# A change to a kernel

A Trainium2 kernel in raw Bass. Each change is traced through the code before it is run; then its result is given, and at the end why.

## The inputs

From the reference program:

~~~python
D_MODEL = 1024
BATCH = 1
SEQ = 2048
DEPTH = 1
D_MIX = D_MODEL
D_MLSTM = D_MIX // 2
N_MLSTM_HEADS = 4
MLSTM_HEAD_DIM = D_MLSTM // N_MLSTM_HEADS
D_CONV = D_MIX - D_MLSTM
CONV_WIDTH = 3
CHUNK = 64
FORGET_BIAS_LO = 3.0
FORGET_BIAS_HI = 6.0
N_GROUPS = 4
EXPERTS_PER_GROUP = 8
N_EXPERTS = N_GROUPS * EXPERTS_PER_GROUP
TOP_K = 2
D_FF_EXPERT = D_MODEL // 2
MOE_BLOCK = 128
RMS_EPS = 1e-6
F_OFF = 4 * D_MLSTM + N_MLSTM_HEADS
D_PROJ = 4 * D_MLSTM + 2 * N_MLSTM_HEADS + 3 * D_CONV
SPLIT_POINTS = (
    D_MLSTM,
    2 * D_MLSTM,
    3 * D_MLSTM,
    4 * D_MLSTM,
    4 * D_MLSTM + N_MLSTM_HEADS,
    4 * D_MLSTM + 2 * N_MLSTM_HEADS,
    4 * D_MLSTM + 2 * N_MLSTM_HEADS + D_CONV,
    4 * D_MLSTM + 2 * N_MLSTM_HEADS + 2 * D_CONV,
)
kernel_name = "hymba_mlstm_shortconv_hmoe_block"
_drawn_inputs = setup_inputs
def setup_inputs(seed: int = 0) -> dict:
    key = jax.random.key(seed)
    ks = jax.random.split(key, 16)
    nrm = jax.random.normal
    x = nrm(ks[0], (BATCH, SEQ, D_MODEL), jnp.float32)
    norm_mix = 1.0 + 0.02 * nrm(ks[1], (DEPTH, D_MODEL), jnp.float32)
    w_in = nrm(ks[2], (DEPTH, D_MODEL, D_PROJ), jnp.float32) * (D_MODEL ** -0.5)
    b_in = 0.01 * nrm(ks[3], (DEPTH, D_PROJ), jnp.float32)
    b_in = b_in.at[:, F_OFF:F_OFF + N_MLSTM_HEADS].add(
        jnp.linspace(FORGET_BIAS_LO, FORGET_BIAS_HI, N_MLSTM_HEADS, dtype=jnp.float32))
    conv_w = nrm(ks[4], (DEPTH, CONV_WIDTH, D_CONV), jnp.float32) * (CONV_WIDTH ** -0.5)
    w_out = nrm(ks[5], (DEPTH, D_MIX, D_MODEL), jnp.float32) * (D_MIX ** -0.5)
    norm_ffn = 1.0 + 0.02 * nrm(ks[6], (DEPTH, D_MODEL), jnp.float32)
    w_group = nrm(ks[7], (DEPTH, D_MODEL, N_GROUPS), jnp.float32) * (D_MODEL ** -0.5)
    b_group = 0.01 * nrm(ks[8], (DEPTH, N_GROUPS), jnp.float32)
    w_expert = nrm(ks[9], (DEPTH, D_MODEL, N_EXPERTS), jnp.float32) * (D_MODEL ** -0.5)
    b_expert = 0.01 * nrm(ks[10], (DEPTH, N_EXPERTS), jnp.float32)
    w_gate = nrm(ks[11], (DEPTH, N_EXPERTS, D_MODEL, D_FF_EXPERT), jnp.float32) * (D_MODEL ** -0.5)
    w_up = nrm(ks[12], (DEPTH, N_EXPERTS, D_MODEL, D_FF_EXPERT), jnp.float32) * (D_MODEL ** -0.5)
    w_down = nrm(ks[13], (DEPTH, N_EXPERTS, D_FF_EXPERT, D_MODEL), jnp.float32) * (D_FF_EXPERT ** -0.5)
    norm_final = 1.0 + 0.02 * nrm(ks[14], (D_MODEL,), jnp.float32)
    return {
        'x': x, 'norm_mix': norm_mix, 'w_in': w_in, 'b_in': b_in, 'conv_w': conv_w,
        'w_out': w_out, 'norm_ffn': norm_ffn, 'w_group': w_group, 'b_group': b_group,
        'w_expert': w_expert, 'b_expert': b_expert, 'w_gate': w_gate, 'w_up': w_up,
        'w_down': w_down, 'norm_final': norm_final,
    }
def setup_inputs(seed=0):
    import zlib
    import numpy as np
    out = dict(_drawn_inputs(seed))
    spreads = {}
    factors = {'b_group': 6.146, 'b_expert': 4.629, 'norm_final': 8.26, 'norm_ffn': 2.729}
    for name, (base, spread) in spreads.items():
        noise = np.random.default_rng([zlib.crc32(name.encode()), seed]).standard_normal(out[name].shape)
        drawn = base * np.exp(spread * noise) if base else spread * noise
        out[name] = jnp.asarray(drawn.astype(out[name].dtype))
    for name, factor in factors.items():
        out[name] = (out[name] * factor).astype(out[name].dtype)
    return out
~~~

## The kernel

This version passes the check below. Parts that the changes do not touch are left out, as marked.

~~~python
import math
from contextlib import ExitStack
import concourse.bass as bass
from concourse import mybir
P = 128
F32 = mybir.dt.float32
I32 = mybir.dt.int32
ALU = mybir.AluOpType
ACT = mybir.ActivationFunctionType
AX = mybir.AxisListType
H = 4
CW = 3
NG, EG = 4, 8
CAP = 160
EPS = 1e-6
NEG = -1e30
def build(nc, x, xT_d, w_slots, channel_d, bias_d, w_out, w_router, late_d, gfin_d, w_gu, w_dn, out):
    _, S, D = x.shape
    NE, FF = w_gu.shape[0], w_dn.shape[1] * 256
    DM = D // 2
    DH = DM // H
    KT = D // P
    NTILE = S // P
    CT = 4
    TB = CT * P
    NB = S // TB
# ... lines 27 to 30 left out
    WC = 256
    WG = WC + 2 * H
# ... lines 33 to 39 left out
    R1 = CAP - P
    TQ = P // R1
    TC = D // TQ
    NR = NG + NE
# ... lines 44 to 47 left out
    hn2_d = nc.dram_tensor("hn2_rows", (S, D), F32, kind="Internal").ap()
# ... lines 49 to 53 left out
    with ExitStack() as ctx:
        sems = {}
        def S_(name):
            if name not in sems:
                sems[name] = ctx.enter_context(nc.semaphore(name))
            return sems[name]
        def sb(name, shape, dt=F32):
            return ctx.enter_context(nc.sbuf_tensor(name, shape, dt))
        PROJ = ctx.enter_context(nc.psum_tensor("ps_proj", [P, 2, 512], F32))
        SC = ctx.enter_context(nc.psum_tensor("ps_scores", [P, 512], F32))
        RB = ctx.enter_context(nc.psum_tensor("ps_rows", [P, 512], F32))
        NUM = ctx.enter_context(nc.psum_tensor("ps_num", [P, 2, 512], F32))
        STA = ctx.enter_context(nc.psum_tensor("ps_state", [P, 2, 512], F32))
# ... lines 67 to 78 left out
        gffn, brt = late[:, 0:D], late[:, D:D + NR]
        wrt = sb("wrt", [P, KT, NR])
# ... lines 81 to 84 left out
        ones = sb("ones", [P, P])
        cmask = sb("cmask", [H, TB])
        ww = [sb(f"ww{i}", [P, KT * WG]) for i in range(2)]
# ... lines 88 to 91 left out
        st2 = sb("st2", [P, 2, 2])
        hnT = sb("hnT", [P, KT, TB])
# ... lines 94 to 100 left out
        uu = sb("uu", [P, MT, TB + 2])
        zz = sb("zz", [P, TB])
        rdiag = zz[:].rearrange("p (t c) -> p t c", c=P)
        yT = sb("yT", [P, KT, TB])
# ... lines 105 to 115 left out
        xres = [sb(f"xres{i}", [P, D]) for i in range(2)]
        x2_pair = sb("x2", [P, 2, D])
        x2 = [x2_pair[:, i, :] for i in range(2)]
        hn2 = [sb(f"hn2_{i}", [P, D]) for i in range(2)]
        rows = [buf[0:H, j * TB:(j + 1) * TB] for buf in (*x2, *hn2) for j in range(2)]
# ... lines 121 to 126 stand in the diff
        wdh = [og[:].rearrange("p t c -> p (t c)"), vx[:].rearrange("p t h e -> p (t h e)")[:, 0:2 * D]]
        wd = [wdh[f // 2][:, (f % 2) * D:(f % 2 + 1) * D] for f in range(FT)]
        assert D == 2 * FF and FT == 4
# ... lines 130 to 135 left out
        idx_x2, idx_out = [sb(f"idx_{i}", [P, NE], I32) for i in ("x2", "out")]
        idx4_x2, idx4_out = [sb(f"idx4_{i}", [P, NE], I32) for i in ("x2", "out")]
# ... lines 138 to 141 left out
        SLOTS = P + TQ * R1
# ... lines 143 to 148 left out
        before = sb("before", [P, CT + 1, NE])
        tab = sb("tab", [2 * NE, CAP])
        tab4 = sb("tab4", [2 * NE, P])
# ... lines 152 to 211 left out
        KH, TH = KT // 2, TB // 2
        SPLIT = ["q", "q", "k", "k", "cc", "cx", "cb", "cc", "cx", "cb"]
        NS, RUN = len(SPLIT), 4
# ... lines 215 to 230 left out
        RQ = len(rounds)
# ... lines 232 to 263 left out
        xraw = wo[:].rearrange("p k n -> p (k n)")[:, 0:KT * TB].rearrange("p (k t) -> p k t", t=TB)
        FIRST_BANK = [PROJ[:, 0, :], PROJ[:, 1, :], NUM[:, 0, :], NUM[:, 1, :],
                      STA[:, 0, :], STA[:, 1, :], PROJ[:, 0, :], PROJ[:, 1, :]]
        XRAW_LOADED = ["xraw_loaded0", "xT_loaded0", "xraw_loaded1", "xT_loaded1"]
# ... lines 268 to 272 left out
        def wsum(s, i, first=False):
            at = 4 if s == 0 and not first else s % 2 if s < RUN else 2 + s % 2
# ... lines 275 to 285 left out
        def out_read(b, p, name):
            return b * NOR + p * len(OUT_READS) + out_read_no[name]
# ... lines 288 to 335 left out
        def own_instruction(eng):
            eng.sem_inc(S_("waits_done"), 1)
        block = ctx.enter_context(nc.Block())
        @block.sync
        def _(sp):
            def load_x(b, t):
                row = (b * CT + t) * P
                if not isinstance(b, int):
                    row = nc.s_assert_within(row, TB, S - P)
                sp.dma_start(xin[t][:], xd[bass.ds(row, P)]).then_inc(S_(f"x_loaded{t}"), 16)
            def load_xT(b, half):
                col = b * TB
                if not isinstance(b, int):
                    col = nc.s_assert_within(col, TB, S - TB)
                src = xT_d[4 * half * P:4 * (half + 1) * P, bass.ds(col, TB)]
                sp.dma_start(hnT[:, 4 * half:4 * half + 4, :], src.rearrange("(k p) t -> p k t", p=P)
                             ).then_inc(S_(f"xT_loaded{half}"), 16)
            def load_xres(b, t):
                sp.dma_start(xres[t % 2][:], xd[bass.ds((b * CT + t) * P, P)]).then_inc(
                    S_(f"xres_loaded{t % 2}"), 16)
            def load_w(n):
                w = KT * (WG if n == OG else WC)
                sp.dma_start(ww[n % 2][:, 0:w], w_slots[n, :, 0:w]).then_inc(S_(f"w_loaded{n % 2}"), 16)
            def load_xraw(j):
# ... lines 360 to 382 stand in the diff
            load_x(0, 2)
            load_x(0, 3)
            load_w(5)
            sp.dma_start(bias[:], bias_d.partition_broadcast(P)).then_inc(S_("biases_loaded"), 16)
            with sp.Fori(0, NB) as b:
                with sp.If(b < 1):
                    for n in range(4):
# ... lines 390 to 394 left out
                        if n == 1:
# ... lines 396 to 400 left out
                            sp.dma_start(wrt[:], w_router.rearrange("p (k n) -> p k n", k=KT)
# ... lines 402 to 442 left out
                sp.dma_start(vflat[:, 0:KH * 512], wt_d[2]).then_inc(S_("w_out_sum_loaded4"), 16)
# ... lines 444 to 456 left out
                for t in range(2, CT):
                    sp.wait_ge(S_("out_read"), out_read(b, 0, "c11"))
                    own_instruction(sp)
                    sp.wait_ge(S_("residual_added"), b * 6 + (1 if t == 2 else 3))
# ... lines 461 to 481 left out
            sp.wait_ge(S_("logits_emptied"), NTILE)
# ... lines 483 to 499 left out
        def _(pe):
# ... lines 501 to 508 left out
            def round_(b, r):
                bank, parts, _ = rounds[r]
                if r < 2:
                    if b > 0:
                        pe.wait_ge(S_("out_read"), out_read(b - 1, 1, ("c11", "c12")[r]))
                    else:
                        pe.wait_ge(S_("bank_emptied"), 3 + r)
                elif RQ <= r < RQ + 2:
                    pe.wait_ge(S_("v_read"), v_read(b, ("c11", "c12")[r - RQ]))
# ... lines 518 to 521 left out
            def part(b, s, i, place, new):
# ... lines 523 to 535 left out
                for k in range(KH):
                    if s == 0 and i in (1, 2):
                        pe.wait_ge(S_("hnT_ready"), b * KT + KH * (i - 1) + k + 1)
# ... lines 539 to 541 left out
            def out_part(b, p, i, place, new):
# ... lines 543 to 547 left out
                if p == 1 and i in (1, 7, 6, 5):
                    pe.wait_ge(S_("out_read"), out_read(b, 0, {1: "c11", 7: "u3", 6: "c12", 5: "c21"}[i]))
                if i in (2, 3, 4):
                    pe.wait_ge(S_("out_read"), out_read(b, p, {2: "p1", 3: "u2", 4: "u4"}[i]))
# ... lines 552 to 576 left out
            def v_part(b, i):
# ... lines 578 to 585 left out
                if i in (2, 3, 4):
                    pe.wait_ge(S_("v_read"), v_read(b, {2: "p1", 3: "u2", 4: "c22"}[i]))
                x_ = {1: hnT[:, 0:KH, 0:TH], 2: hnT[:, KH:KT, 0:TH], 3: hnT[:, KH:KT, TH:TB],
                      4: xsum[3], 5: xsum[0], 6: xsum[1], 7: xsum[2]}[i]
                w_ = v_place(i).rearrange("p (k c) -> p k c", c=WC)
                for m in range(2):
                    for k in range(KH):
                        mm = pe.matmul(V_BANK[i][:, m * WC:(m + 1) * WC], x_[:, k, m * P:(m + 1) * P], w_[:, k, :],
                                       start=(i not in (2, 4) and m == 0 and k == 0), stop=(k == KH - 1),
                                       skip_group_check=True)
                mm.then_inc(S_("v_part_done"), 1)
            def norm_rows(b):
                pe.wait_ge(S_("rdiag_ready"), b + 1)
                pe.matmul(RB[:], ones[:], zz[:], start=True, stop=True
                          ).then_inc(S_("norm_rows_done"), 1)
            pe.sem_inc(S_("hn2T_done"), 2)
            pe.sem_inc(S_("logits_done"), 1)
            def first_gates():
                for k in range(KT):
# ... lines 605 to 612 stand in the diff
                        mm = pe.matmul(FIRST_BANK[t][:, 0:WC], xraw[:, k, t * P:(t + 1) * P], slot_weights(4, k, 0, WC),
                                       start=(k == 0), stop=(k == KT - 1))
                        if k == KT - 1:
                            mm.then_inc(S_("proj_done"), 1)
                w_here(0, 5)
                for t in range(CT):
                    if t >= 2:
                        pe.wait_ge(S_("bank_emptied"), t - 1)
                    for k in range(KT):
                        mm = pe.matmul(FIRST_BANK[CT + t][:, 0:WG], xraw[:, k, t * P:(t + 1) * P],
                                       slot_weights(5, k, 0, WG), start=(k == 0), stop=(k == KT - 1))
                    mm.then_inc(S_("proj_done"), 1)
# ... lines 625 to 635 stand in the diff
                for half in range(2):
                    for i in range(4):
# ... lines 638 to 649 stand in the diff
                pe.wait_ge(S_("mask_ready"), r)
                pe.matmul(SC[:, 0:CT * NE], upper[:], picks[:, 384:384 + CT * NE], start=True, stop=False)
                pe.matmul(SC[:, 0:CT * NE], ones[:], before[:, 0:CT].rearrange("p t e -> p (t e)"), start=False,
                          stop=True).then_inc(S_("ranks_done"), 1)
            def route_table(r):
                pe.wait_ge(S_("hot_ready"), r)
                for i in range(JT):
                    mm = pe.matmul(RB[0:2 * NE, 0:CAP], tok_w[:, i * 2 * NE:(i + 1) * 2 * NE],
                                   hot[i // CT][:, i % CT, :], start=(i == 0), stop=(i == JT - 1))
                mm.then_inc(S_("table_done"), 1)
            def half_ranks(i):
                pe.wait_ge(S_("mask_ready"), NB + i)
                pe.matmul(RB[:, 0:TL * NE], upper[:], picks[:, 384:384 + TL * NE], start=True, stop=False)
                pe.matmul(RB[:, 0:TL * NE], ones[:], before[:, i * TL:(i + 1) * TL].rearrange("p t e -> p (t e)"),
# ... lines 664 to 675 left out
            for b in range(NB):
# ... lines 677 to 695 left out
                pe.wait_ge(S_("table_added"), b)
# ... lines 697 to 719 left out
                for c in range(CT):
# ... lines 721 to 742 left out
                    if c == 0:
                        pe.wait_ge(S_("hn2T_ready"), b * 2 * CT)
# ... lines 745 to 769 left out
                for p in range(2):
                    if p == 1 and b < NB - 1:
                        norm_rows(b + 1)
                    for i, bank, new in OUT_PARTS:
                        out_part(b, p, i, OUT_BANK[bank], new)
                        if p == 1 and i == 1:
                            router_turn(b, 0)
                        if p == 1 and i == 7:
                            router_logits(b * CT, 0)
                        if p == 1 and i == 6:
                            router_turn(b, 1)
                        if p == 1 and i == 2:
# ... lines 782 to 790 stand in the diff
            pe.matmul(SC[:, 2 * NE:4 * NE], tab4[:], ident[0:2 * NE, 0:2 * NE], start=False, stop=False,
                      skip_group_check=True)
            half_table(0)
            half_ranks(1)
            pe.wait_ge(S_("logits_emptied"), NTILE)
            pe.matmul(STA[:, 0, 0:NE], ones[:], before[:, CT, :], start=True, stop=True)
            half_table(1).then_inc(S_("table_turned"), 1)
            GU = [PROJ[:, 0, :], PROJ[:, 1, :], SC[:], RB[:]]
            YM = [STA[:, 1, :], NUM[:, 0, :]]
            YT = NUM[:, 1, 0:TC]
            def x_transposes(k, emptied_items):
# ... lines 802 to 808 left out
                if kind(k) == "S":
# ... lines 810 to 832 left out
            def down(k, turned):
                small = kind(k) == "S"
                for half in range(2):
                    if half == 1:
                        pe.wait_ge(S_("xT_ready"), parts_before(turned))
# ... lines 838 to 862 left out
            with pe.Fori(0, OVG) as g:
                with pe.If(g * OVS < n):
# ... lines 865 to 870 left out
        def _(act):
# ... lines 872 to 874 left out
                    act.activation(xin[t][:], xin[t][:], ACT.Square, accum_out=ssx[:, 0, t:t + 1]
                                   ).then_inc(S_("ss_ready"), 1)
# ... lines 877 to 886 stand in the diff
                ex = picks[:, 0:(NG + 1) * tiles]
                act.wait_ge(S_("route_exp_in"), r)
                act.activation(ex, ex, ACT.Exp).then_inc(S_("route_exp"), 1)
            with act.Fori(0, NB) as b:
                with act.If(b > 0):
                    router_act(b * CT - 1)
                    route_exp(b, CT)
                def exp_o(s):
                    for t in range(CT):
                        sm, k_, per = emptied(number[("o", (s, t))])
                        act.wait_ge(sm, b * per + k_)
                        half = og[:, t, s * WC:(s + 1) * WC]
# ... lines 899 to 902 left out
                with act.If(b < 1):
# ... lines 904 to 912 left out
                act.activation(rows[4][:, :], RB[0:H, :], ACT.Abs).then_inc(S_("soft_step"), 1)
# ... lines 914 to 953 left out
                def squares_of(t):
                    g = b * CT + t
                    act.wait_ge(S_("out_read"), x2_whole(b, t))
                    own_instruction(act)
                    act.dma_start(x2_d[bass.ds(g * P, P)], x2[t % 2][:]).then_inc(S_(f"x2_stored{t % 2}"), 16)
# ... lines 959 to 965 left out
                def store_rows(t):
                    g = b * CT + t
                    act.wait_ge(S_("hn2_ready"), g + 1)
                    act.dma_start(hn2_d[bass.ds(g * P, P)], hn2[t % 2][:]).then_inc(S_(f"hn2_stored{t % 2}"), 16)
                squares_of(0)
                squares_of(1)
                store_rows(0)
                router_act(b * CT)
                store_rows(1)
                router_act(b * CT + 1)
                squares_of(2)
                with act.If(b > NB - 2):
                    route_exp(NB, TL)
                    router_act(NTILE - 2)
                    own_instruction(act)
                squares_of(3)
                store_rows(2)
                with act.If(b < NB - 1):
# ... lines 984 to 993 stand in the diff
                    act.activation(xT[:, 4 * half:4 * half + 4, 0:P], NUM[:, half, :].rearrange("p (k t) -> p k t", k=4),
                                   ACT.Copy).then_inc(S_("xT_ready"), 1)
                if kind(k) == "S":
                    return
                act.wait_ge(S_("xT_done"), parts_before(k) + 3)
                act.activation(xT[:, :, P:CAP].rearrange("p (j c) i -> p j c i", j=TQ),
                               STA[:, 0, 0:TC].rearrange("p (c j i) -> p j c i", j=TQ, i=R1),
                               ACT.Copy).then_inc(S_("xT_ready"), 1)
            def silu(k):
                n_ = columns[kind(k)]
                for half in range(2):
# ... lines 1005 to 1008 left out
                    for m in (2 * half, 2 * half + 1):
                        src = [PROJ[:, 0, :], PROJ[:, 1, :], SC[:], RB[:]][m]
# ... lines 1011 to 1030 left out
            with act.Fori(0, OVG) as g:
                with act.If(g * OVS < n):
# ... lines 1033 to 1035 left out
                        silu(i)
                        row_squares(i)
        @block.gpsimd
# ... lines 1039 to 1048 stand in the diff
            pool.memset(vx[:, :, :, DH:E1], 1.0).then_inc(m, 1)
            pool.memset(mp[:], 0.0).then_inc(m, 1)
            pool.memset(mhalf[:], -0.5).then_inc(m, 1)
# ... lines 1052 to 1063 left out
            for tile, step, base in ((order, -1, EG), (eidx, 1, 0), (ksteps, CAP, 0), (item_n, 1, 0), (slot_no[:, 0:CAP], 1, 0)):
                pool.iota(tile[:, :], pattern=[[step, tile.shape[1]]], base=base, channel_multiplier=0,
                          allow_small_or_imprecise_dtypes=True).then_inc(rc, 1)
            for j in range(1, TQ):
# ... lines 1068 to 1081 left out
            pool.memset(tab[:], 0.0).then_inc(rc, 1)
            pool.memset(before[:], 0.0).then_inc(rc, 1)
            pool.memset(over_pad, 0.0).then_inc(rc, 1)
            pool.wait_ge(rc, 13 + TQ)
            pool.iota(over_pad[:, :, 0:1], pattern=[[1, CAP], [0, 1]], base=S, channel_multiplier=0,
                      allow_small_or_imprecise_dtypes=True).then_inc(rc, 1)
            for j in range(TQ):
                pool.wait_ge(rc, 14 + TQ + j)
                pool.memset(jcol[j * R1:(j + 1) * R1], j).then_inc(rc, 1)
            pool.wait_ge(rc, NRC - 1)
            pool.memset(kept_first[:, 0:1], -64.0 * 2 * S).then_inc(rc, 1)
# ... lines 1093 to 1102 left out
            def weight_sums(b, s):
# ... lines 1104 to 1115 left out
                elif s == RUN:
                    pool.wait_ge(S_("out_read"), b * NOR)
# ... lines 1118 to 1125 left out
                at = (b * NS + s) * 4
                pool.tensor_tensor(wsum(s, 1, first), a21, a22, ALU.add).then_inc(ready, 1)
                pool.wait_ge(ready, at + 1)
# ... lines 1129 to 1131 left out
                pool.wait_ge(ready, at + 2)
                own_instruction(pool)
                pool.tensor_tensor(wsum(s, 4, first), a12, wsum(s, 2, first), ALU.subtract).then_inc(ready, 1)
            def w_out_sums(step):
# ... lines 1136 to 1165 left out
                for j in range(2):
                    store(2, j, xres[j][:])
            def load_w_v():
                for t_, n, kh in ((hn2[0], 7, 0), (hn2[1], 7, 1), (xres[0], 6, 0), (xres[1], 6, 1)):
                    pool.dma_start(t_[:], w_slots[n, :, kh * VQ:(kh + 1) * VQ]).then_inc(S_("w_v_loaded"), 16)
            def w_v_sums():
                a11, a12, a21, a22 = [t_[:] for t_ in (xres[0], xres[1], hn2[0], hn2[1])]
# ... lines 1173 to 1180 left out
                pool.tensor_tensor(a11, a22, a11, ALU.subtract).then_inc(made, 1)
                pool.wait_ge(made, 3)
                pool.dma_start(wv_d[1], a11).then_inc(kept, 16)
# ... lines 1184 to 1189 stand in the diff
            load_w_v()
            weight_sums(0, 0)
            with pool.Fori(0, NB) as b:
                for s in range(1, RUN):
                    weight_sums(b, s)
                    if s == 1:
                        with pool.If(b < 1):
                            w_v_sums()
                            own_instruction(pool)
                    if s == 2:
                        with pool.If(b < 1):
                            w_out_sums(0)
                            own_instruction(pool)
                    if s == 3:
                        with pool.If(b < 1):
# ... lines 1205 to 1209 left out
                with pool.If(b < 1):
# ... lines 1211 to 1213 left out
                    weight_sums(b, s)
                with pool.If(b < NB - 1):
                    weight_sums(b + 1, 0)
# ... lines 1217 to 1222 stand in the diff
                                       ALU.add).then_inc(S_("ms2_ready"), 1)
                    pool.wait_ge(S_("ms2_ready"), g + 1)
                    if t >= 2:
                        pool.wait_ge(S_("hn2_ready"), g - 1)
                    else:
                        pool.wait_ge(S_("hn2_ready"), b * CT)
                    pool.tensor_tensor(st2[:, t % 2, 1:2], st2[:, t % 2, 0:1], mhalf[:], ALU.pow
                                       ).then_inc(S_("rs2_ready"), 1)
            pool.wait_ge(S_("over_cleared"), 16)
            for i in range(2):
                pool.wait_ge(S_(f"hn2_stored{i}"), 16 * NTILE // 2)
                pool.wait_ge(S_(f"x2_stored{i}"), 16 * NTILE // 2)
            def gather(k, col, turned, tail_after=None):
                pool.wait_ge(S_("xT_done"), parts_before(turned))
                own_instruction(pool)
                pool.indirect_dma_start(xg[:], None, hn2_d, bass.IndirectOffsetOnAxis(ap=idx[:, col:col + 1], axis=0),
                                        bounds_check=S - 1, oob_is_err=False
                                        ).then_inc(S_("x_gathered"), 16)
                if kind(k) == "S":
# ... lines 1242 to 1331 left out
            with pool.Fori(0, OVG) as g:
                with pool.If(g * OVS < n):
                    with pool.Fori(0, OVS) as j:
# ... lines 1335 to 1341 left out
                        pool.dma_start(over_l[:, 0, :], over_d[bass.ds(o * CAP, P)]).then_inc(S_("over_loaded"), 16)
# ... lines 1343 to 1345 left out
                        pool.wait_ge(S_("over_loaded"), 16 * (TQ + 1) * (o + 1))
# ... lines 1347 to 1357 left out
                        pool.tensor_scalar(over_l[:, 1, 0:1], over_l[:, 1, 0:1], float(TQ), None, ALU.mult).then_inc(st, 1)
# ... lines 1359 to 1378 left out
        def _(dve):
# ... lines 1380 to 1384 left out
            def norm_scaled(b, half):
                dve.wait_ge(S_("norm_rows_done"), b + 1)
                dve.wait_ge(S_(f"xT_loaded{half}"), 16 * (b + 1))
                for k in range(4 * half, 4 * half + 4):
                    dve.scalar_tensor_tensor(out=hnT[:, k, :], in0=hnT[:, k, :], scalar=gmix[:, k:k + 1], in1=RB[:],
                                             op0=ALU.mult, op1=ALU.mult).then_inc(S_("hnT_ready"), 1)
            def gate_first(n):
# ... lines 1392 to 1394 left out
                if s == 1:
                    dve.scalar_tensor_tensor(out=gt[:, t, :], in0=ps[:, WC:WG], scalar=r_, in1=bgt, op0=ALU.mult,
                                             op1=ALU.add).then_inc(S_("gates_ready"), 1)
                dve.scalar_tensor_tensor(out=og[:, t, s * WC:(s + 1) * WC], in0=ps[:, 0:WC], scalar=r_,
                                         in1=bvo[:, 1, s * WC:(s + 1) * WC], op0=ALU.mult, op1=ALU.add
# ... lines 1400 to 1410 stand in the diff
            norm_diagonals(0)
            dve.wait_ge(S_("biases_loaded"), 16)
# ... lines 1413 to 1416 left out
            for k in range(KT):
                dve.tensor_tensor(hnT[:, k, :], xraw[:, k, :], RB[:], ALU.mult).then_inc(S_("hnT_ready"), 1)
            def x_sums(b, which):
                b11, b12 = hnT[:, 0:KH, 0:TH], hnT[:, 0:KH, TH:TB]
                b21, b22 = hnT[:, KH:KT, 0:TH], hnT[:, KH:KT, TH:TB]
# ... lines 1422 to 1439 left out
            def logits(g, t):
                dve.wait_ge(S_("logits_done"), g + 2)
                dve.wait_ge(S_("rs2_ready"), g + 2)
# ... lines 1443 to 1456 left out
            class Route:
# ... lines 1458 to 1518 left out
                def counts(self):
                    if self.t0 == 0:
                        self.then(dve.tensor_copy(before[:, 0], before[:, CT]))
                    for t in range(self.T):
                        at = self.t0 + t
# ... lines 1524 to 1564 left out
            def route_added(r):
                dve.wait_ge(S_("table_done"), r)
                dve.tensor_tensor(tab[:], tab[:], RB[0:2 * NE, 0:CAP], ALU.add).then_inc(S_("table_added"), 1)
# ... lines 1568 to 1583 left out
            with dve.Fori(0, NB) as b:
# ... lines 1585 to 1588 left out
                def sums(r):
# ... lines 1590 to 1593 left out
                    for s, name, h in reads:
                        ps = PROJ[:, bank, h * TH:(h + 1) * TH]
                        b0, b1 = part_bias(s, 0), part_bias(s, 1)
                        c11, c12, c21, c22 = [target(s, m, t) for m in range(2) for t in range(2)]
# ... lines 1598 to 1606 left out
                        if name == "u4":
                            dve.wait_ge(Q, summed(b, s, "u2"))
                            dve.tensor_tensor(c12, ps, c21, ALU.add).then_inc(Q, 1)
                        if name == "c11":
                            dve.tensor_scalar(c11, ps, b0, None, ALU.add).then_inc(Q, 1)
                        if name == "c22":
                            dve.wait_ge(Q, summed(b, s, "u4"))
# ... lines 1614 to 1620 left out
                        if name == "c21":
                            if (s, "u3") in sum_no:
                                dve.wait_ge(Q, summed(b, s, "u3"))
# ... lines 1624 to 1675 left out
                def v_reads(names):
                    c11, c12, c21, c22 = [vx[:, 2 * t:2 * t + 2, 2 * ch:2 * ch + 2, 0:DH] for ch in range(2)
# ... lines 1678 to 1683 left out
                    for name in names:
# ... lines 1685 to 1696 left out
                        if name == "u4":
                            dve.tensor_tensor(c12, ps, c21, ALU.add).then_inc(R, 1)
                        if name == "c22":
                            dve.tensor_tensor(c22, ps, c12, ALU.add).then_inc(R, 1)
                        if name == "c12":
                            dve.tensor_tensor(c12, ps, c12, ALU.add).then_inc(R, 1)
                        if name == "c21":
                            dve.tensor_tensor(c21, ps, c21, ALU.add).then_inc(R, 1)
                        if name == "d22":
                            dve.tensor_tensor(c22, c22, rise, ALU.add).then_inc(R, 1)
# ... lines 1707 to 1755 left out
                dve.tensor_tensor(rows[4][:, :].rearrange("h (c t) -> h c t", c=CT),
                                  rows[2][:, :].rearrange("h (c t) -> h c t", c=CT),
                                  r_end.broadcast_to([H, CT, P]), ALU.add).then_inc(S_("rows_w_ready"), 1)
# ... lines 1759 to 1770 left out
                dve.tensor_copy(cols[:], STA[:, 0, 0:5 * CT * H]).then_inc(S_("cols_ready"), 1)
                dve.wait_ge(S_("cols_ready"), b + 1)
                dve.tensor_copy(uu[:, :, 0:2], uu[:, :, TB:TB + 2]).then_inc(S_("halo_ready"), 1)
                dve.wait_ge(S_("halo_ready"), b + 1)
                EM, DC = 2 * CT * H, 3 * CT * H
                def gate_u(m):
                    s = RUN + 1 + 3 * (m // 2)
                    dve.wait_ge(S_("sums_out"), summed(b, s, "c21" if m % 2 else "c12"))
                    dve.tensor_tensor(uu[:, m, 2:TB + 2], uu[:, m, 2:TB + 2], cc[:, m % 2, :], ALU.mult
                                      ).then_inc(S_("u_ready"), 1)
                def taps(m):
# ... lines 1782 to 1785 left out
                    dve.tensor_scalar(y, uu[:, m, 0:TB], cwc[:, 0, m:m + 1], None, ALU.mult).then_inc(z, 1)
# ... lines 1787 to 1790 left out
                def gated(m):
# ... lines 1792 to 1794 left out
                    dve.wait_ge(S_("sums_out"), summed(b, s, "c21" if m % 2 else "c12"))
                    dve.tensor_tensor(y, y, cc[:, m % 2, :], ALU.mult).then_inc(S_("conv_ready"), 1)
                def ysums(p, which):
                    tA, tB = slice(2 * p * P, (2 * p + 1) * P), slice((2 * p + 1) * P, (2 * p + 2) * P)
                    a11, a12, a21, a22 = yT[:, 0:KH, tA], yT[:, KH:KT, tA], yT[:, 0:KH, tB], yT[:, KH:KT, tB]
                    ready, at = S_("ysum_ready"), b * 8 + p * 4
                    for i in which:
# ... lines 1802 to 1805 left out
                        if i == 2:
                            dve.wait_ge(ready, at + 2)
                            dve.tensor_tensor(ysum(p, 2), ysum(p, 1), a11, ALU.subtract).then_inc(ready, 1)
                        if i == 4:
                            dve.wait_ge(ready, at + 3)
                            dve.tensor_tensor(ysum(p, 4), a12, ysum(p, 2), ALU.subtract).then_inc(ready, 1)
                sums(RQ)
                for c in range(CT):
# ... lines 1814 to 1826 left out
                    at = RQ + 1 + 5 * c
# ... lines 1828 to 1893 left out
                def out_reads(p, names):
                    c11, c12, c21, c22 = [x2[m][:, h * 512:(h + 1) * 512] for m in range(2) for h in range(2)]
                    r11, r12, r21, r22 = [xres[m][:, h * 512:(h + 1) * 512] for m in range(2) for h in range(2)]
# ... lines 1897 to 1899 left out
                    for name in names:
                        if name in ("p1", "u2"):
                            m = 0 if name == "p1" else 1
                            g = b * CT + 2 * p + m
                            if p == 1:
# ... lines 1905 to 1908 left out
                                dve.wait_ge(S_("hn2_ready"), b * CT + m + 1)
                            else:
# ... lines 1911 to 1914 left out
                                dve.wait_ge(S_("hn2_ready"), b * CT)
                            own_instruction(dve)
                        if name in ("c11", "r12", "r21"):
                            m = 1 if name == "r21" else 0
                            dve.wait_ge(S_(f"xres_loaded{m}"), 16 * (2 * b + p + 1))
# ... lines 1920 to 1925 left out
                        if name in reads:
                            dve.wait_ge(Q, out_read(b, p, reads[name]))
                        if name in ("r12", "r21", "r22"):
                            dve.wait_ge(Q, out_read(b, p, "u3"))
                        if name in ("c12", "c21"):
                            dve.wait_ge(A, b * 6 + p * 3 + (1 if name == "c12" else 3))
# ... lines 1932 to 1937 left out
                        if name == "u4":
                            dve.tensor_tensor(c12, ps, c21, ALU.add).then_inc(Q, 1)
                        if name == "c22":
                            dve.tensor_tensor(c22, ps, c12, ALU.add).then_inc(Q, 1)
                        if name == "u3":
                            dve.tensor_tensor(c21, ps, c21, ALU.add).then_inc(Q, 1)
                        if name == "r12":
                            dve.tensor_tensor(c12, c12, r12, ALU.add).then_inc(A, 1)
                        if name == "r21":
                            dve.tensor_tensor(c21, c21, r21, ALU.add).then_inc(A, 1)
                        if name == "r22":
                            dve.tensor_tensor(c22, c22, r22, ALU.add).then_inc(A, 1)
                        if name == "c12":
                            dve.tensor_tensor(c12, ps, c12, ALU.add).then_inc(Q, 1)
                        if name == "c21":
                            dve.tensor_tensor(c21, ps, c21, ALU.add).then_inc(Q, 1)
                def normed_rows(t):
                    g = b * CT + t
                    if t >= 2:
                        dve.wait_ge(S_(f"hn2_stored{t % 2}"), 16 * (2 * b + 1))
                        own_instruction(dve)
                    dve.wait_ge(S_("rs2_ready"), g + 2)
                    own_instruction(dve)
                    dve.scalar_tensor_tensor(out=hn2[t % 2][:], in0=x2[t % 2][:], scalar=st2[:, t % 2, 1:2],
                                             in1=gffn, op0=ALU.mult, op1=ALU.mult).then_inc(S_("hn2_ready"), 1)
                early = Route(NB, 0, TL, 0, [hot_half[0][:, j] for j in range(2)], RB)
# ... lines 1964 to 1968 left out
                out_reads(0, ("p1",))
# ... lines 1970 to 1973 left out
                out_reads(0, ("u2", "c11", "u4", "c22", "u3", "r12", "r21", "r22"))
                with dve.If(b < NB - 1):
                    norm_diagonals(b + 1)
                    own_instruction(dve)
# ... lines 1978 to 1983 stand in the diff
                    own_instruction(dve)
                logits(b * CT, 0)
                with dve.If(b < NB - 1):
                    norm_scaled(b + 1, 1)
                    own_instruction(dve)
                out_reads(1, ("u2",))
                with dve.If(b < NB - 1):
                    x_sums(b + 1, (1,))
                    own_instruction(dve)
                out_reads(1, ("c11",))
                logits(b * CT + 1, 1)
                with dve.If(b < NB - 1):
                    x_sums(b + 1, (3,))
                    own_instruction(dve)
                with dve.If(b > NB - 2):
# ... lines 1999 to 2005 stand in the diff
                    early.counts()
                    own_instruction(dve)
                out_reads(1, ("c21",))
                normed_rows(2)
                with dve.If(b > NB - 2):
                    early.weights()
                    early.rows_token()
                    early.rows_weight()
# ... lines 2014 to 2025 stand in the diff
            last.groups(NTILE)
            last.first()
# ... lines 2028 to 2030 left out
            last.rows_token()
            last.weights()
# ... lines 2033 to 2038 stand in the diff
                at[0] += 1
                ins.then_inc(it, 1)
                dve.wait_ge(it, at[0])
# ... lines 2042 to 2050 left out
            def decoded(rows_, code, n_, pad_, after):
                above = prod3.rearrange("p r e -> p (r e)")[:, 0:n_ * EG].rearrange("p (r g) -> p r g", g=EG)
                then(dve.tensor_tensor(above, code.unsqueeze(2).broadcast_to([P, n_, EG]),
                                       code8[:].unsqueeze(1).broadcast_to([P, n_, EG]), ALU.is_gt))
# ... lines 2055 to 2193 left out
            def rows_finished(k, col):
# ... lines 2195 to 2226 left out
                dve.tensor_reduce(parts[:, TQ:TQ + 1], parts[:, 0:TQ], AX.X, ALU.add).then_inc(ts, 1)
# ... lines 2228 to 2237 left out
            dve.wait_ge(S_("gfin_loaded"), 16 * (1 + TQ))
# ... lines 2239 to 2254 left out
def _packed(i):
    import numpy as np
    P = 128
# ... lines 2258 to 2270 left out
    w_slots = np.zeros((len(cols), P, d // P * (wc + h2)), np.float32)
# ... lines 2272 to 2302 left out
~~~

## The check

Each version is built for the chip and then run in the instruction-level simulator with its race detector on. The run must end, and the outputs must be finite and agree with the reference within bounds. A version can fail by a data race, a semaphore race, a deadlock, NaN or inf, wrong values, a read of memory that it has not written, or a refusal by the build. The simulator fills memory that was never written with NaN and refuses most reads of bytes that still belong to an earlier tile. The race detector takes semaphore waits and drains, with what follows from them, as order. Queue order serves between TensorE's matmuls and transposes, except in the row-tile case below; on another engine it does not order a compute instruction's write after an earlier compute instruction's read, whatever the distance. It also counts as data races, when nothing orders them, two engines on one PSUM bank and 32-partition quadrant, reads included; two matmuls from different row tiles of one tiling mode into one bank and quadrant; and two Pool instructions in which different Q7 cores both read or both write the same 16 partitions, the cores being counted from each operand's start partition. A wait on an engine's compute instruction covers its earlier compute instructions. Most reads of SBUF or PSUM bytes last written under another tensor's name are refused, padding included.

## Change 1, to the kernel above

~~~diff
--- before.py
+++ after.py
@@ -121,6 +121,7 @@
         rows[2] = rows[7]
         row3 = x2_pair[:].rearrange("p i (h t) -> p (i h) t", t=TB)
         hn2T = sb("hn2T", [P, KT, P])
+        hn2T_last = hnT[:].rearrange("p k t -> p (k t)")[:, 0:KT * P].rearrange("p (k t) -> p k t", t=P)
         lg = sb("lg", [P, CT, NR])
         NWS = KT // 2
         wgu = [wo[:, 2 * j:2 * j + 2, :].rearrange("p a n -> p (a n)") for j in range(NWS)]
@@ -360,23 +361,18 @@
                 src = xT_d[2 * j * P:2 * (j + 1) * P, 0:TB]
                 sp.dma_start(xraw[:, 2 * j:2 * j + 2, :], src.rearrange("(k p) t -> p k t", p=P)
                              ).then_inc(S_(XRAW_LOADED[j]), 16)
-            def load_first_x(k):
-                sp.dma_start(xraw[:, k, :], xT_d[k * P:(k + 1) * P, 0:TB]
-                             ).then_inc(S_(XRAW_LOADED[0] if k else "x_first_loaded"), 16)
-            def load_first_w(k0, k1, name):
-                at = slice(k0 * WC, k1 * WC)
-                sp.dma_start(ww[0][:, at], w_slots[4, :, at]).then_inc(S_(name), 16)
+            def load_first_w(half):
+                at = slice(half * KH * WC, (half + 1) * KH * WC)
+                sp.dma_start(ww[0][:, at], w_slots[4, :, at]).then_inc(S_("w_loaded0" if half else "w_first_loaded"), 16)
             def load_v(b, i):
                 src = {1: w_slots[6, :, 0:VQ], 2: w_slots[6, :, VQ:2 * VQ], 4: w_slots[7, :, VQ:2 * VQ],
                        5: wv_d[0], 6: wv_d[1], 7: wv_d[2], 3: wv_d[3]}[i]
                 sp.dma_start(v_place(i), src).then_inc(v_loaded(0, i)[0], 16)
-            load_first_x(0)
-            load_first_w(0, 1, "w_first_loaded")
-            load_first_x(1)
-            load_first_w(1, KH, "w_second_loaded")
+            load_xraw(0)
+            load_first_w(0)
             load_xraw(1)
-            load_first_w(KH, KT, "w_loaded0")
             load_x(0, 0)
+            load_first_w(1)
             load_xraw(2)
             load_x(0, 1)
             load_xraw(3)
@@ -605,8 +601,6 @@
                     pe.wait_ge(S_("xg_ready"), k + 1)
                     if k == 0:
                         pe.wait_ge(S_("w_first_loaded"), 16)
-                    if k == 1:
-                        pe.wait_ge(S_("w_second_loaded"), 16)
                     if k == KH:
                         w_here(0, 4)
                     for t in range(CT):
@@ -625,11 +619,6 @@
                     if t == 0:
                         pe.wait_ge(S_("masks_ready"), 1)
                         norm_rows(0)
-            def warm_up(n):
-                pe.wait_ge(S_("mask_step"), 1)
-                for i in range(n):
-                    pe.matmul(RB[:, 0:P], ones[:], ones[:], start=True, stop=True)
-            warm_up(7)
             first_gates()
             def router_turn(b, t):
                 pe.wait_ge(S_("out_read"), x2_whole(b, t))
@@ -638,12 +627,12 @@
                         k = 4 * half + i
                         mm = pe.transpose(NUM[:, half, i * P:(i + 1) * P], x2[t % 2][:, k * P:(k + 1) * P], ident[:])
                     mm.then_inc(S_("hn2T_done"), 1)
-            def router_logits(g, t):
+            def router_logits(g, t, turned=hn2T):
                 pe.wait_ge(S_("wrt_ready"), 1)
                 pe.wait_ge(S_("hn2T_ready"), 2 * g + 2)
                 pe.wait_ge(S_("logits_emptied"), g)
                 for k in range(KT):
-                    mm = pe.matmul(STA[:, 0, 0:NR], hn2T[:, k, :], wrt[:, k, :], start=(k == 0),
+                    mm = pe.matmul(STA[:, 0, 0:NR], turned[:, k, :], wrt[:, k, :], start=(k == 0),
                                    stop=(k == KT - 1))
                 mm.then_inc(S_("logits_done"), 1)
             def route_ranks(r):
@@ -782,9 +771,10 @@
                             router_logits(b * CT + 1, 1)
             router_turn(NB - 1, CT - 2)
             half_ranks(0)
+            pe.wait_ge(S_("hn2T_ready"), 2 * (NTILE - 2) + 2)
+            router_turn(NB - 1, CT - 1)
             router_logits(NTILE - 2, CT - 2)
-            router_turn(NB - 1, CT - 1)
-            router_logits(NTILE - 1, CT - 1)
+            router_logits(NTILE - 1, CT - 1, hn2T_last)
             pe.wait_ge(S_("table_added"), NB)
             pe.matmul(SC[:, 0:2 * NE], tab[:, 0:P], ident[0:2 * NE, 0:2 * NE], start=True, stop=False,
                       skip_group_check=True)
@@ -877,10 +867,10 @@
             act.dma_start(by_channel[:], channel_d).then_inc(S_("by_channel_loaded"), 16)
             norm_squares(0)
             act.wait_ge(S_("by_channel_loaded"), 16)
-            def router_act(g):
+            def router_act(g, to=hn2T):
                 act.wait_ge(S_("hn2T_done"), 2 * g + 4)
                 for half in range(2):
-                    act.activation(hn2T[:, 4 * half:4 * half + 4, :],
+                    act.activation(to[:, 4 * half:4 * half + 4, :],
                                    NUM[:, half, :].rearrange("p (k t) -> p k t", k=4),
                                    ACT.Copy).then_inc(S_("hn2T_ready"), 1)
             def route_exp(r, tiles):
@@ -984,10 +974,13 @@
                     router_act(b * CT + 2)
                     own_instruction(act)
                 with act.If(b > NB - 2):
-                    router_act(NTILE - 1)
+                    router_act(NTILE - 1, hn2T_last)
                     own_instruction(act)
-                store_rows(3)
+                with act.If(b < NB - 1):
+                    store_rows(3)
             route_exp(NB + 1, TL)
+            act.wait_ge(S_("hn2_ready"), NTILE)
+            act.dma_start(hn2_d[S - P:S], hn2[1][:]).then_inc(S_("hn2_stored1"), 16)
             def x_turned(k):
                 for half in range(2):
                     act.wait_ge(S_("xT_done"), parts_before(k) + half + 1)
@@ -1039,10 +1032,10 @@
         def _(pool):
             pool.sem_inc(S_("rs2_ready"), 1)
             m = S_("mask_step")
-            pool.memset(ones[:], 1.0).then_inc(m, 1)
             pool.memset(ident[:], 0.0).then_inc(m, 1)
             pool.memset(cneg[:], 0.0).then_inc(m, 1)
             pool.memset(upper[:], 1.0).then_inc(m, 1)
+            pool.memset(ones[:], 1.0).then_inc(m, 1)
             pool.memset(cmask[:], 1.0).then_inc(m, 1)
             pool.memset(uu[:], 0.0).then_inc(m, 1)
             pool.memset(cst[:], 0.0).then_inc(m, 1)
@@ -1184,6 +1177,15 @@
                 pool.tensor_tensor(a12, a12, a11, ALU.subtract).then_inc(made, 1)
                 pool.wait_ge(made, 4)
                 pool.dma_start(wv_d[3], a12).then_inc(kept, 16)
+            def last_residuals():
+                b = NB - 1
+                for m, n, read in ((0, 1, "c22"), (1, 0, "u3"), (1, 1, "u3")):
+                    pool.wait_ge(S_(f"xres_loaded{m}"), 16 * 2 * (b + 1))
+                    pool.wait_ge(S_("out_read"), out_read(b, 1, "u3"))
+                    own_instruction(pool)
+                    half = slice(n * 512, (n + 1) * 512)
+                    pool.tensor_tensor(x2[m][:, half], x2[m][:, half], xres[m][:, half], ALU.add
+                                       ).then_inc(S_("residual_added"), 1)
             def clear_over_slots():
                 pool.dma_start(over_d[0:OVMAX * CAP].rearrange("(k s) o -> k (s o)", k=OVMAX),
                                over_pad.rearrange("k s o -> k (s o)")).then_inc(S_("over_cleared"), 16)
@@ -1217,6 +1219,9 @@
                     norm_scales(b + 1)
                 for t in range(CT):
                     g = b * CT + t
+                    if t == 2:
+                        with pool.If(b > NB - 2):
+                            last_residuals()
                     pool.wait_ge(S_("ss2_ready"), g + 1)
                     own_instruction(pool)
                     pool.tensor_scalar(st2[:, t % 2, 0:1], st1[:, t % 2, 3:4], 1.0 / D, EPS, ALU.mult,
@@ -1400,11 +1405,8 @@
                                          ).then_inc(S_("bank_emptied"), 1)
             dve.wait_ge(S_("by_channel_loaded"), 16)
             for j in range(4):
+                dve.wait_ge(S_(XRAW_LOADED[j]), 16)
                 for k in (2 * j, 2 * j + 1):
-                    if k == 0:
-                        dve.wait_ge(S_("x_first_loaded"), 16)
-                    else:
-                        dve.wait_ge(S_(XRAW_LOADED[j]), 16)
                     dve.tensor_scalar(xraw[:, k, :], xraw[:, k, :], gmix[:, k:k + 1], None, ALU.mult
                                       ).then_inc(S_("xg_ready"), 1)
             dve.wait_ge(S_("masks_ready"), 1)
@@ -1978,6 +1980,12 @@
                 out_reads(0, ("c12", "c21"))
                 normed_rows(0)
                 normed_rows(1)
+                with dve.If(b > NB - 2):
+                    dve.wait_ge(S_("table_added"), NB - 1)
+                    dve.tensor_copy(tab4[:].rearrange("n (j i) -> n j i", j=TQ),
+                                    tab[:, P:CAP].unsqueeze(1).broadcast_to([2 * NE, TQ, R1])
+                                    ).then_inc(S_("table_added"), 1)
+                    own_instruction(dve)
                 out_reads(1, ("p1",))
                 with dve.If(b < NB - 1):
                     norm_scaled(b + 1, 0)
@@ -1999,7 +2007,11 @@
                     early.groups(NTILE - TL)
                     early.first()
                     own_instruction(dve)
-                out_reads(1, ("u4", "c22", "u3", "r12", "r21", "r22", "c12"))
+                out_reads(1, ("u4", "c22", "u3"))
+                with dve.If(b < NB - 1):
+                    out_reads(1, ("r12", "r21", "r22"))
+                    own_instruction(dve)
+                out_reads(1, ("c12",))
                 with dve.If(b > NB - 2):
                     early.second()
                     early.masks()
@@ -2014,12 +2026,10 @@
                     logits(NTILE - 2, CT - 2)
                     early.place()
                     early.one_hot()
-                    dve.wait_ge(S_("table_added"), NB - 1)
-                    dve.tensor_copy(tab4[:].rearrange("n (j i) -> n j i", j=TQ),
-                                    tab[:, P:CAP].unsqueeze(1).broadcast_to([2 * NE, TQ, R1])
-                                    ).then_inc(S_("table_added"), 1)
                     own_instruction(dve)
-                normed_rows(3)
+                with dve.If(b < NB - 1):
+                    normed_rows(3)
+                    own_instruction(dve)
             logits(NTILE - 1, CT - 1)
             dve.sem_inc(rt, NSTEP - early.n)
             last = Route(NB, TL, TL, 2 * TL, [hot_half[1][:, j] for j in range(2)], RB)
@@ -2033,6 +2043,10 @@
             last.rows_weight()
             last.place()
             last.one_hot()
+            dve.wait_ge(S_("hn2_stored1"), 16 * (2 * (NB - 1) + 1))
+            dve.wait_ge(S_("rs2_ready"), NTILE + 1)
+            dve.scalar_tensor_tensor(out=hn2[1][:], in0=x2[1], scalar=st2[:, 1, 1:2], in1=gffn, op0=ALU.mult,
+                                     op1=ALU.mult).then_inc(S_("hn2_ready"), 1)
             it = S_("item_step")
             at = [0]
             def then(ins):
~~~

### Trace

1. The hunks in order.
- `hn2T_last`: a view of the first KT*P = 1024 columns of `hnT`.
- sync: first x and weight loads become coarser; `x_first_loaded` and `w_second_loaded` go.
- PE: the `w_second_loaded` wait and `warm_up(7)` into RB go; `router_logits` takes an operand; the tail turns tile NTILE-1 before the logits of NTILE-2.
- ACT: `router_act` takes a target; the last `store_rows(3)` moves behind `route_exp(NB + 1, TL)`.
- Pool: the `ones` memset moves to fourth; `last_residuals` adds xres into x2 in the last block.
- DVE: the xraw waits become uniform; the `tab4` copy moves up; r12, r21, r22 are skipped in the last block; the last `normed_rows(3)` moves behind `last.one_hot()`.

2. First loads. `load_xraw(0)` raises `xraw_loaded0` by 16, and DVE waits 16 before k=0 and k=1. `load_first_w(0)` writes columns 0 to KH*WC and raises `w_first_loaded`; PE waits it at k=0, covering k=0..3. `load_first_w(1)` raises `w_loaded0` by 16 once, as the old third piece did, so `w_here(0, 4)` at k=KH sees the same count. Each consumer still waits for its bytes.

3. `ones` and `warm_up`. The only printed PE wait on `mask_step` went with `warm_up`. With ident, cneg and upper each one place earlier, a hidden wait naming their old places is only stricter than needed. `ones` now lands at count 4. Its first printed PE reader is `norm_rows(0)`, behind `masks_ready`. The lines that raise `masks_ready` are left out; nothing printed reads `ones` sooner.

4. Does the tail on PE overwrite NUM while ACT reads it? `hn2T_done` starts at 2 and rises 2 per tile, so `router_act(g)` waits 2g+4 rightly. `router_act(NTILE-2)` brings `hn2T_ready` to 2(NTILE-2)+2, exactly the new PE wait before `router_turn(NB - 1, CT - 1)`. NUM is therefore read out before it is rewritten. ACT's last copy may run beside PE's logits of NTILE-2, but writes `hnT` while those read `hn2T`. `router_logits(NTILE-1)` waits 2(NTILE-1)+2, after both halves of `hn2T_last`.

5. Is `hnT` still in use when ACT writes it? Its last printed readers are the PE parts of block NB-1 and DVE's `x_sums`, feeding those parts. The turn that raises `hn2T_done` to 2(NTILE-1)+4 comes later in PE order, and a wait on it covers the earlier matmuls. `norm_scaled(b+1)` is skipped at b=NB-1. The view keeps the tensor name `hnT`, so the name rule is met.

6. Could the new order on PE hang? The turn of NTILE-1 waits `x2_whole(b,3)`, which needs DVE's c21. DVE issues c21 before `logits(NTILE - 2, CT - 2)`, so it does not need those logits first. The extra `hn2T_ready` wait needs ACT's `router_act(NTILE-2)`, issued before `squares_of(3)`; its own wait is for the turn of CT-2, already issued, and ACT's `squares_of(2)` and `route_exp(NB, TL)` ahead of it need DVE's c12 and `early.second()`, which DVE issues before c21. No cycle appears.

7. `last_residuals`, b=NB-1. DVE has issued p1, u2, c11, u4, c22, u3; Pool waits `out_read(b, 1, "u3")` and xres at 16*2*NB, which equals DVE's former 16*(2b+p+1). DVE's reads and writes of c12, c21, c22 through u3 are then done. Pool raises `residual_added` to 6b+4, 6b+5, 6b+6. DVE's c12 waits 6b+4, c21 waits 6b+6, so r22 has landed before c21 as well. Sync waits only 6b+1 and 6b+3 on this semaphore, both from DVE at p=0; Pool's u3 wait stands after those increments. The three adds touch distinct halves in SBUF, start at partition 0, and are legal on Pool.

8. Pool position. The call stands at t=2, before `ss2_ready` of that tile, which itself needs c12 and so r12. Scales of tiles 0 and 1 were issued already, so DVE's `normed_rows(0)` and `(1)` were served. No circle.

9. `tab4` copied early: is table NB-1 added by then? The DVE line calling `route_added` is left out. PE, however, waits `table_added >= b` before its c loop and thus before OUT_PARTS; DVE's out_reads need those parts. So `table_added` is NB-1 by DVE's earlier work, and the moved copy is not before its source. It raises NB, the value PE's tail waits for; the other printed PE waits name smaller values.

10. The late row. DVE waits `hn2_stored1 >= 16*(2*(NB-1)+1)`: two stores a block make this the store of tile 1 of the last block. `rs2_ready >= NTILE+1` is 1 plus NTILE scales. It then raises `hn2_ready` to NTILE. Pool's t=3 wait is `hn2_ready >= NTILE-2`, met by tile 1, so the delay blocks nothing there. ACT's store waits NTILE and adds the last 16, totalling 16*NTILE/2, which Pool's gathers wait for. The rows land before any gather. `last` needs ACT only up to `route_exp(NB+1)`, which precedes the store, so DVE and ACT do not wait crosswise.

11. Could x2[1], gffn or hn2[1] be overwritten in the longer interval? Formerly `logits_emptied >= NTILE`, awaited by sync, also implied that `normed_rows(3)` had finished, as it stood earlier on DVE; it no longer does. Sync's loads after that wait are left out, as are the placements of Route's buffers and of gfin. If one landed on `late`, `x2` or `hn2`, it would race. Printed names give wgu on `wo` and wd on `og` and `vx`, none of these three. The suspicion has no printed line to rest on and remains a residual risk.

12. Weighing. Counts, order and bank use agree everywhere printed. The riskiest new access is the late read of `x2[1]` and gffn with the write of `hn2[1]`; the `hn2_stored1` and `rs2_ready` waits close its printed neighbours, and Pool's `hn2_stored1` wait closes the gather. The forecast is a pass, with a data race over a hidden alias as the main alternative.

Verdict before the run: it passes the check (chance of passing: 70 in 100).

### Result

The version passed the check. It also gave the right result on a Trainium2 chip.

## Why change 1 passed

A near version deadlocked:

~~~text
DeadlockException: Deadlock detected!
simulate(): machine quiescent with 43 timeline(s) still parked — deadlock:
  core 0 I-10466: parked on SemWait { wait: SyncWait { sync_type: semaphore, id: 203, ant_name: Some("hn2_stored1"), wait_mode: sem_ge_imm, wait_value: Some(128), wait_reg: None }, receive_overhead_ns: 8 }
  core 0 I-13896: parked on SemWait { wait: SyncWait { sync_type: semaphore, id: 198, ant_name: Some("route_exp"), wait_mode: sem_ge_imm, wait_value: Some(5), wait_reg: None }, receive_overhead_ns: 7 }
[cut]
~~~

From that version to this one:

~~~diff
--- before.py
+++ after.py
@@ -977,6 +977,9 @@
                     router_act(NTILE - 1, hn2T_last)
                     own_instruction(act)
-                store_rows(3)
+                with act.If(b < NB - 1):
+                    store_rows(3)
             route_exp(NB + 1, TL)
+            act.wait_ge(S_("hn2_ready"), NTILE)
+            act.dma_start(hn2_d[S - P:S], hn2[1][:]).then_inc(S_("hn2_stored1"), 16)
             def x_turned(k):
                 for half in range(2):
~~~

The easiest break was ACT's program order. The change puts the last row's `dve.scalar_tensor_tensor(out=hn2[1][:]` behind `last.one_hot()`, and only that instruction brings `hn2_ready` to NTILE = 16. By then DVE's last route has waited on `route_exp`, in lines that are left out. ACT raises that count once each for r = 1, 2, 3, then `route_exp(NB, TL)` makes 4 and `route_exp(NB + 1, TL)` makes 5. The store waiting for 16 must therefore follow the fifth exponential. The guard `with act.If(b < NB - 1):` and the later `act.wait_ge(S_("hn2_ready"), NTILE)` keep it there.

In the near version `store_rows(3)` also ran in the last block, with `act.wait_ge(S_("hn2_ready"), g + 1)`, g + 1 = 16, ahead of `route_exp(NB + 1, TL)`. ACT waited for DVE's row and DVE for ACT's exponential. The message fits: I-13896 waits `route_exp` 5, likely DVE. I-10466 waits `hn2_stored1` 128 = 16 * 16 // 2, likely Pool before its gathers, lacking the eighth store. ACT's own wait is probably in the cut part. The rule is from the code: an engine's later instruction cannot release its earlier wait.

The trace in hindsight. The forecast was right. Step 10 decided it: it put `route_exp(NB+1)` ahead of the late store and found no crossed wait, exactly the order the near version breaks. Its counts recompute: 16*(2*3+1) = 112 is the seventh store on `hn2_stored1`, NTILE+1 = 17, and the final total is 128.

Step 3 rests on left-out lines for `masks_ready`, step 6 for `x2_whole`, step 9 for the `route_added` call, step 11 for the loads after `logits_emptied`. The pass settles the doubt of step 11 for the simulator, and the chip gave the right result in its run.

To carry over. When a producer is moved behind a later phase on one engine, check that every engine waiting for it has already issued what that phase needs, and move its wait behind that signal.
